# A change to a kernel

A Trainium2 kernel in Tile. Each change is traced through the code before it is run; then its result is given, and at the end why.

## The inputs

From the reference program:

~~~python
D_MODEL = 1024
BATCH = 1
SEQ = 1024
DEPTH = 2
MEM_LEN = 256
BRANCH_WIDTH = D_MODEL // 2
N_BRANCH = 3
DA_QK_DIM = 64
DA_V_DIM = 2 * DA_QK_DIM
DA_WIDTH = BRANCH_WIDTH
DA_HEADS = DA_WIDTH // DA_V_DIM
DA_QK_WIDTH = 2 * DA_HEADS * DA_QK_DIM
RW_HEAD = 64
RW_WIDTH = BRANCH_WIDTH
RW_HEADS = RW_WIDTH // RW_HEAD
RW_DECAY_LORA = 64
RW_AAA_LORA = 64
RW_SHIFT_WIDTH = 3 * RW_WIDTH + RW_DECAY_LORA + RW_AAA_LORA
MU_SPLITS = (RW_WIDTH, 2 * RW_WIDTH, 3 * RW_WIDTH, 3 * RW_WIDTH + RW_DECAY_LORA)
CA_HEADS = 4
CA_WIDTH = BRANCH_WIDTH
CA_HEAD_DIM = CA_WIDTH // CA_HEADS
ROPE_THETA = 500000.0
ROPE_FRAC = 4
Q_BLOCK = 128
NORM_EPS = 1e-6
GN_EPS = 64e-5
IN_SIZES = (
    DA_QK_WIDTH, DA_QK_WIDTH, DA_WIDTH, DA_WIDTH,
    RW_WIDTH, RW_WIDTH, RW_WIDTH, RW_DECAY_LORA, RW_AAA_LORA,
    RW_WIDTH,
    CA_WIDTH, CA_WIDTH,
    N_BRANCH * D_MODEL,
)
IN_WIDTH = sum(IN_SIZES)
IN_SPLITS = tuple(sum(IN_SIZES[:i + 1]) for i in range(len(IN_SIZES) - 1))
def setup_inputs(seed: int = 0) -> dict:
    key = jax.random.key(seed)
    ks = jax.random.split(key, 24)
    L = DEPTH
    n = lambda k, shape, s: s * jax.random.normal(k, shape, jnp.float32)
    return {
        'x': n(ks[0], (BATCH, SEQ, D_MODEL), 1.0),
        'mem': n(ks[1], (BATCH, MEM_LEN, D_MODEL), 1.0),
        'norm_g': 1.0 + n(ks[2], (L, D_MODEL), 0.05),
        'mem_norm_g': 1.0 + n(ks[3], (L, D_MODEL), 0.05),
        'w_in': n(ks[4], (L, D_MODEL, IN_WIDTH), D_MODEL ** -0.5),
        'w_mem_kv': n(ks[5], (L, D_MODEL, 2 * CA_WIDTH), D_MODEL ** -0.5),
        'da_q_norm': 1.0 + n(ks[6], (L, DA_QK_DIM), 0.05),
        'da_k_norm': 1.0 + n(ks[7], (L, DA_QK_DIM), 0.05),
        'da_lambda': n(ks[8], (L, 4, DA_QK_DIM), 0.1),
        'da_subln': 1.0 + n(ks[9], (L, DA_V_DIM), 0.05),
        'rw_mu': jax.random.uniform(ks[10], (L, RW_SHIFT_WIDTH), jnp.float32),
        'rw_w0': -3.0 + n(ks[11], (L, RW_WIDTH), 1.0),
        'rw_w_up': n(ks[12], (L, RW_DECAY_LORA, RW_WIDTH), 0.1),
        'rw_a0': n(ks[13], (L, RW_WIDTH), 0.1),
        'rw_a_up': n(ks[14], (L, RW_AAA_LORA, RW_WIDTH), RW_AAA_LORA ** -0.5),
        'rw_k_k': 0.85 + n(ks[15], (L, RW_WIDTH), 0.05),
        'rw_k_a': 1.0 + n(ks[16], (L, RW_WIDTH), 0.05),
        'rw_r_k': n(ks[17], (L, RW_HEADS, RW_HEAD), 0.1),
        'rw_ln_g': 1.0 + n(ks[18], (L, RW_WIDTH), 0.05),
        'rw_ln_b': n(ks[19], (L, RW_WIDTH), 0.02),
        'ca_q_norm': 1.0 + n(ks[20], (L, CA_HEAD_DIM), 0.05),
        'ca_k_norm': 1.0 + n(ks[21], (L, CA_HEAD_DIM), 0.05),
        'w_branch': n(ks[22], (L, N_BRANCH, BRANCH_WIDTH, D_MODEL), BRANCH_WIDTH ** -0.5),
        'w_out': n(ks[23], (L, D_MODEL, D_MODEL), D_MODEL ** -0.5),
    }
def setup_inputs(seed=0):
    import zlib
    import numpy as np
    out = dict(_drawn_inputs(seed))
    spreads = {}
    factors = {'mem_norm_g': 8.0,
     'da_q_norm': 3.146,
     'da_k_norm': 3.028,
     'da_lambda': 3.619,
     'da_subln': 3.262,
     'rw_a0': 3.156,
     'rw_k_k': 3.698,
     'rw_ln_b': 6.058,
     'ca_q_norm': 8.0,
     'ca_k_norm': 8.0}
    for name, (base, spread) in spreads.items():
        noise = np.random.default_rng([zlib.crc32(name.encode()), seed]).standard_normal(out[name].shape)
        drawn = base * np.exp(spread * noise) if base else spread * noise
        out[name] = __import__('jax').numpy.asarray(drawn.astype(out[name].dtype))
    for name, factor in factors.items():
        out[name] = (out[name] * factor).astype(out[name].dtype)
    return out
~~~

## The kernel

This version passes the check below. Parts that the changes do not touch are left out, as marked.

~~~python
import math
from contextlib import ExitStack
from itertools import islice
import numpy as np
import concourse.bass as bass
import concourse.tile as tile
from concourse import mybir
from concourse._compat import with_exitstack
F32 = mybir.dt.float32
F32R = mybir.dt.float32r
BF16 = mybir.dt.bfloat16
I32 = mybir.dt.int32
AF = mybir.ActivationFunctionType
ALU = mybir.AluOpType
AX = mybir.AxisListType
P = 128
S = 1024
D = 1024
DEPTH = 2
NK = D // P
M = 256
NT = S // P
C = 64
EPS = 1e-6
# ... lines 25 to 27 left out
T_DAQ, T_DAK, T_DAV, T_DAZ = 0, 4, 8, 12
# ... lines 29 to 31 left out
_sizes = dict(g=8, mg=8, mu=13, w0=4, a0=4, kk=4, ka=4, rk=4, lg=4, lb=4,
              caq=1, cak=1, daq=1, dak=1, sub=1)
PC, _o = {}, 0
for _k, _n in _sizes.items():
    PC[_k] = (_o, _o + _n)
    _o += _n
NPAR = _o
_csizes = dict(ident=128, bones=128, mask=128)
CC, _o = {}, 0
for _k, _n in _csizes.items():
    CC[_k] = (_o, _o + _n)
    _o += _n
NCON = _o
# ... lines 45 to 51 stand in the diff
def constants():
    c = np.zeros((P, NCON), np.float32)
    def part(name):
        return c[:, CC[name][0]:CC[name][1]]
    part("ident")[:] = np.eye(P)
    blk = np.arange(P) // 64
    part("bones")[:] = blk[:, None] == blk[None, :]
    att = np.zeros((P, 2 * S + P), np.float32)
    s = np.arange(64)[:, None]
    t = np.arange(64)[None, :]
    m = np.concatenate([s <= t, s < t], axis=1)
    part("mask")[:] = np.concatenate([m, m], axis=0)
    att[:, 2 * S:] = np.where(np.arange(P)[:, None] >= np.arange(P)[None, :], 0.0, NEG)
    inv = (np.float32(1.0) / (np.float32(500000.0) ** (np.arange(0, 16, 2, dtype=np.float32) / np.float32(16)))).astype(np.float32)
    ang = (np.arange(S, dtype=np.float32)[None, :] * inv[:, None]).astype(np.float32).astype(np.float64)
    att[:, :S] = 1.0
    for b in (0, 8, 64, 72):
        att[b:b + 8, :S] = np.cos(ang)
        att[b:b + 8, S:2 * S] = np.sin(ang) if b % 64 else -np.sin(ang)
    return c, att
def layout(inp):
# ... lines 73 to 79 left out
    def twice(a):
        return np.concatenate([a, a], axis=1)[:, :, None]
    lam = np.broadcast_to(f["da_lambda"].reshape(L, 1, 256), (L, P, 256))
    par = np.concatenate([
# ... lines 84 to 86 left out
        twice(f["da_q_norm"]), twice(f["da_k_norm"]), f["da_subln"][:, :, None]], axis=2)
# ... lines 88 to 103 left out
def trunk(ctx, tc, io, out, layers=DEPTH, dump=None):
    nc = tc.nc
    PSUM, DRAM = bass.MemoryType.PSUM, bass.MemoryType.DRAM
    cp = ctx.enter_context(tc.tile_pool(name="cp", bufs=1))
    lp = ctx.enter_context(tc.tile_pool(name="lp", bufs=1))
    hp = ctx.enter_context(tc.tile_pool(name="hp", bufs=1))
    wp = ctx.enter_context(tc.tile_pool(name="wp", bufs=2))
    tp = ctx.enter_context(tc.tile_pool(name="tp", bufs=2))
    dp = ctx.enter_context(tc.tile_pool(name="dp", bufs=1, space=DRAM))
    pj = ctx.enter_context(tc.tile_pool(name="pj", bufs=2, space=PSUM))
    pa = ctx.enter_context(tc.tile_pool(name="pa", bufs=2, space=PSUM))
    pu = ctx.enter_context(tc.tile_pool(name="pu", bufs=1, space=PSUM))
    pg = ctx.enter_context(tc.tile_pool(name="pg", bufs=3, space=PSUM))
# ... lines 117 to 135 left out
    def ttv(o, a, b, op, eng=None):
        (eng or nc.vector).tensor_tensor(o, a, b, op=op)
    def stt(o, a, s, b, op0, op1):
        nc.vector.scalar_tensor_tensor(o, a, s, b, op0=op0, op1=op1)
# ... lines 140 to 142 left out
    def rsqrt(o, ms, n, scale, eps, post=1.0, tag="rs"):
        v = tp.tile([P, 16], F32, name="rs_v", tag=tag + "_v")[:, :n]
        t = tp.tile([P, 16], F32, name="rs_t", tag=tag + "_t")[:, :n]
        i = tp.tile([P, 16], I32, name="rs_i", tag=tag + "_i")[:, :n]
        nc.vector.tensor_scalar(v, ms, scale, eps, op0=ALU.mult, op1=ALU.add)
        nc.vector.tensor_scalar(i, v.bitcast(I32), 1, None, op0=ALU.arith_shift_right)
        nc.vector.tensor_scalar(i, i, -1, 0x5F3759DF, op0=ALU.mult, op1=ALU.add)
        y = i.bitcast(F32)
        for k in range(3):
            ttv(t, y, y, ALU.mult)
            stt(t, t, -0.5, v, ALU.mult, ALU.mult)
            if k < 2:
                stt(y, t, 1.5, y, ALU.add, ALU.mult)
            else:
                stt(o, t, 1.5, y, ALU.add, ALU.mult)
        if post != 1.0:
            nc.vector.tensor_scalar(o, o, post, None, op0=ALU.mult)
    def weight(src, eng=None, wp=wp):
        raw = wp.tile([P, 8 * P], F32, name="w_raw", tag="w_raw", bufs=2)
# ... lines 162 to 174 left out
    def half(h):
        return slice(h * 512, h * 512 + 512)
    def project(h, l, j, take, eng=None):
        w = weight(io["w_in"][l, j], eng)
        for hf in range(2):
            ps = pj.tile([P, 512], F32, name="ps_pj", tag="pj")
            product(ps, w, h, NK, slice(0, P), half(hf))
            taken(take, hf, ps)
    later = []
    def taken(take, hf, ps):
        old = later[:]
# ... lines 186 to 189 left out
        for n, then in old:
# ... lines 191 to 195 left out
    def put_off(then, n=1):
        later.append((n, then))
    def in_steps(gen, n=2):
        def then():
            if next(gen, then) is not then:
                put_off(then, n)
        put_off(then)
    def run_later():
        while later:
            later.pop(0)[1]()
    def transpose(o, i):
        nc.tensor.transpose(o, i, ident)
    def token_sums(ps, sq, n, rhs, first=True, last=True):
# ... lines 209 to 212 left out
    def token_sums3(mp, ss, sq, rhs, bufs=2, eng=None):
# ... lines 214 to 217 left out
        def sums(first, ss=ss):
# ... lines 219 to 233 left out
    def pcol(l, name, i=0):
        return par[:, l, PC[name][0] + i:PC[name][0] + i + 1]
    y_d = dp.tile([3, 4, P, S], F32, name="y_d")
    z_d = dp.tile([3, 4, P, S], F32, name="z_d")
# ... lines 238 to 261 left out
        m = lp.tile([P, 13 + 8 + 8 + 4 + 8 + 8], F32, name="misc", tag="misc")
# ... lines 263 to 281 left out
        nc.vector.tensor_scalar(q["sub"], pc("sub"), 1.0 - lam_init, None, op0=ALU.mult)
# ... lines 283 to 288 left out
        nc.vector.tensor_reduce(e2, pr, axis=AX.X, op=ALU.add)
# ... lines 290 to 299 left out
    def memory_norm(kb, mp, mt):
# ... lines 301 to 307 left out
        ss = pg.tile([P, 512], F32, name="ps_ss", tag="g")
# ... lines 309 to 322 left out
    def memory_store(mp, l, kv, r2, gqk):
        for jj in range(2):
            sq = mp.tile([P, 512], F32, name="sq", bufs=2)
            nc.scalar.activation(sq, kv[:, jj * 2:jj * 2 + 2, :].rearrange("p j m -> p (j m)"), AF.Square)
            if jj == 0:
                first = sq
        yield
        ss = pg.tile([P, 512], F32, name="ps_ss", tag="g")
# ... lines 331 to 334 left out
        ttv(rv, ss[:, :8].rearrange("p (j t) -> p j t", t=2), r2[:, 2:4].unsqueeze(1).to_broadcast([P, 4, 2]), ALU.mult)
        rsqrt(r, r, 8, 1.0 / P, EPS)
        ttv(rv, rv, r2[:, 0:2].unsqueeze(1).to_broadcast([P, 4, 2]), ALU.mult)
        yield
        for jj in range(2):
            rb = pg.tile([P, 512], F32, name="ps_rb", tag="g")
            spread(rb, r[:, jj * 4:jj * 4 + 4], 4, 1)
            js = slice(jj * 2, jj * 2 + 2)
            stt(kv[:, js, :].rearrange("p j m -> p (j m)"), kv[:, js, :].rearrange("p j m -> p (j m)"),
                gqk[:, l:l + 1], rb, ALU.mult, ALU.mult)
            yield
        for j in range(4, 8, 2):
            pt = pg.tile([P, 512], F32, name="ps_t", tag="g")
            for t in range(4):
                transpose(pt[:, t * P:(t + 1) * P], kv[:, j + t // 2, (t % 2) * P:(t % 2) * P + P])
            kvt = kv[:, j:j + 2, :].rearrange("p j (t d) -> p j t d", t=2)
            for t in range(2):
                nc.scalar.activation(kvt[:, :, t, :], pt.rearrange("p (j t d) -> p j t d", j=2, t=2)[:, :, t, :], AF.Copy,
                                     scale=r2[:, t:t + 1])
        for j in (0, 4):
            nc.gpsimd.dma_start(kv_d[l, j:j + 4].rearrange("j p m -> p j m"), kv[:, j:j + 4, :])
    def take_silu(n, i):
        def take(hf, ps):
            th = tp.tile([P, 512], F32, name="z_t", tag="tb", bufs=TB)
            nc.scalar.activation(th, ps, AF.Tanh, scale=0.5)
            stt(th, th, 1.0, ps, ALU.add, ALU.mult)
            nc.gpsimd.dma_start(z_d[n, i][:, half(hf)], th)
        return take
    def take_gate(n, d):
        def take(hf, ps):
            tg = tp.tile([P, 512], F32, name="z_t", tag="tb", bufs=TB)
            nc.scalar.activation(tg, ps, AF.Tanh, scale=0.5)
            nc.gpsimd.dma_start(g_d[n, d][:, half(hf)], tg)
        return take
# ... lines 369 to 374 stand in the diff
        def steps(self, h, l):
            ahead = None
            for t, (j, take) in enumerate(self.items):
                w = ahead or weight(io["w_in"][l, j])
                ahead = weight(io["w_in"][l, self.items[t + 1][0]]) if t + 1 < len(self.items) else None
                for hf in range(2):
                    ps = pj.tile([P, 512], F32, name="ps_pj", tag="pj")
                    n = 0
                    for k in range(NK):
                        for a, b in ((0, 0), (0, 1), (1, 0)):
                            nc.tensor.matmul(ps, w[a][:, k, :], h[b][:, k, half(hf)],
                                             start=n == 0, stop=n == 3 * NK - 1)
                            n += 1
# ... lines 388 to 394 stand in the diff
                    next(self.gen)
        def until(self, n):
            while self.done < n:
                next(self.gen)
    def shifted(l, q, mp, mi, hf, ps, carry, o):
        m = mp.tile([P, 513], F32, name="sh_m", bufs=2)
        if hf == 0:
            nc.gpsimd.memset(m[:, 0:1], 0.0)
        else:
            nc.scalar.copy(m[:, 0:1], carry)
        nc.scalar.activation(m[:, 1:513], ps, AF.Identity, scale=pcol(l, "mu", mi))
        if hf == 0:
            nc.scalar.copy(carry, m[:, 512:513])
        stt(o, ps, q["omu"][:, mi:mi + 1], m[:, 0:512], ALU.mult, ALU.add)
    def lora_inputs(l, q, h, ch, mp):
        lw = [ch.tile([P, S], F32R, name=f"lw{i}") for i in range(2)]
        carry = mp.tile([P, 1], F32, name="carry", bufs=4)
        def take(hf, ps):
# ... lines 413 to 415 left out
            for i in range(2):
                a, b = (slice(0, 64), slice(64, 128))[::1 - 2 * i]
                nc.scalar.activation(lw[i][a, half(hf)], raw[a], AF.Copy)
                ttv(lw[i][b, half(hf)], raw[a], lw[i][a, half(hf)].bitcast(F32), ALU.subtract)
        project(h, l, T_LORA, take)
        return lw
    def lora_weights(l, mp):
# ... lines 423 to 426 left out
        for i in range(2):
            a, b = (slice(0, 64), slice(64, 128))[::1 - 2 * i]
            nc.scalar.activation(hi[i][a], raw[a], AF.Copy)
            nc.scalar.activation(hi[i][b], raw[a], AF.Copy)
# ... lines 431 to 433 left out
    def rwkv_project(l, q, h, mp, lora, lw, dc, p):
# ... lines 435 to 437 left out
        def tile(hf, n, shape=(P, 512), bufs=2):
            T[hf][n] = mp.tile(list(shape), F32, name="o_" + n, bufs=bufs)
            return T[hf][n]
# ... lines 441 to 469 left out
        def take_k(hf, ps):
# ... lines 471 to 477 left out
            def then():
                sums(hf == 0)
                rn = mp.tile([P, 8], F32, name="rn", bufs=2)
                nc.vector.tensor_scalar(rn, ss[:, hf * 8:hf * 8 + 8], 2.0, 2e-24, op0=ALU.mult, op1=ALU.max)
                nc.vector.reciprocal(rn, rn)
                b = tp.tile([P, 512], F32, name="spread", tag="ta", bufs=TA)
                nc.scalar.copy(b.rearrange("p (j f) -> p j f", f=C), rn.unsqueeze(2).to_broadcast([P, 8, C]))
                def then2():
                    rb = pg.tile([P, 512], F32, name="ps_rb", tag="g")
                    for j in range(4):
                        transpose(rb[:, j * P:(j + 1) * P], b[:, j * P:(j + 1) * P])
                    di, dd = t["dn"][:, :, 1:65], t["dd"]
                    ra, kb = tile(hf, "ra", (P, 8, P)), tile(hf, "kb", (P, 8, P), 1)
                    stt(ra[:, :, 64:128], c3(k), q["nkk"][:, p:p + 1], dd[:, :, 0:64], ALU.mult, ALU.mult)
                    stt(k, k, pcol(l, "kk", p), rb, ALU.mult, ALU.mult)
                    stt(k, t["ta"], 1.0, k, ALU.add, ALU.mult)
                    ttv(kb[:, :, 0:64], c3(t["kf"]), di, ALU.mult, nc.gpsimd)
                    ttv(kb[:, :, 64:128], c3(k), di, ALU.mult)
                    store(kb_d, kb.rearrange("p c t -> p (c t)"), hf)
                put_off(then2)
# ... lines 498 to 502 left out
        def take_r(hf, ps):
# ... lines 504 to 509 left out
            def then():
                pb = pg.tile([P, 512], F32, name="ps_bo", tag="g")
                nc.tensor.matmul(pb, bones, r, start=True, stop=True)
                ttv(t["v"], pb, t["v"], ALU.mult)
                store(bv_d, t["v"], hf)
            put_off(then)
        carry = {n: mp.tile([P, 1], F32, name="carry_" + n, bufs=2) for n in "kvr"}
        for hf in range(2):
            decay(hf)
        ss = pu.tile([P, 512], F32, name="ps_ss", tag="u")
        for t, take in ((T_RWK, take_k), (T_RWV, take_v), (T_RWR, take_r)):
            project(h, l, t + p, take)
    def rwkv_run(l, ch, dc, sts, fill):
# ... lines 523 to 531 left out
        def scores(x):
            x["sc"] = ch.tile([P, 4, 4, 2, P], F32, name="sc")
            for pr, hd, hc, _ in heads:
                ps = pg.tile([P, 512], F32, name="ps_sc", tag="g")
                for c in range(4):
                    nc.tensor.matmul(ps[:, c * P:(c + 1) * P], x["kb"][hc, pr, c, :], x["ra"][hc, pr, c, :],
                                     start=True, stop=True)
                ttv(x["sc"][:, pr, :, hd, :], ps.rearrange("p (n t) -> p n t", t=P),
                    mask.unsqueeze(1).to_broadcast([P, 4, P]), ALU.mult)
# ... lines 541 to 611 left out
        def chunk(x, a, c, n, yn):
# ... lines 613 to 622 left out
            if n < 15:
                d = pu.tile([P, 512], F32, name="ps_e", tag="u")
                for pr, hd, hc, cols in heads:
                    nc.tensor.matmul(d[hc, pr * 64:pr * 64 + 64], kn[:, pr, c, hc], vu[:, pr, c, hc], start=pr == 0, stop=True,
                                     skip_group_check=True)
# ... lines 628 to 638 left out
            for pr, hd, hc, cols in heads:
                nc.tensor.matmul(a[0:64, cols], sc[:, pr, c, hd, 0:64], vu[:, pr, c, hc], start=False, stop=True,
                                 skip_group_check=True)
# ... lines 642 to 654 left out
        def finish(yn, qt):
            for du in range(2):
                both = slice(du * 2, du * 2 + 2)
                zs = ch.tile([P, 2, 256], F32, name="rzs", bufs=2)
                bv = ch.tile([P, 2, 256], F32, name="rbv", bufs=2)
                nc.sync.dma_start(zs, z_d[1, both][:, :, qt * 256:qt * 256 + 256].rearrange("e p t -> p e t"))
                nc.sync.dma_start(bv, bv_d[qt][:, both])
                ps = pg.tile([P, 512], F32, name="ps_y", tag="g")
                for j in range(4):
                    p = du * 2 + j // 2
                    transpose(ps[:, j * P:(j + 1) * P], yn[:, j % 2, p * P:p * P + P])
                y = ch.tile([P, 2, 256], F32, name="ry", bufs=2)
                for e in range(2):
                    nc.scalar.activation(y[:, e, :], ps[:, e * 256:e * 256 + 256], AF.Identity,
                                         scale=pcol(l, "lg", du * 2 + e), bias=pcol(l, "lb", du * 2 + e))
                ttv(y, y, bv, ALU.add)
                ttv(y, y, zs, ALU.mult, nc.gpsimd)
                nc.gpsimd.dma_start(y_d[1, both][:, :, qt * 256:qt * 256 + 256].rearrange("e p t -> p e t"), y)
        x = load(0)
        fill(F_0)
        old = None
        for qt in range(4):
            scores(x)
            by_tokens(x)
            ahead = load(qt + 1) if qt < 3 else None
# ... lines 680 to 695 left out
            old = (yn, qt)
# ... lines 697 to 700 left out
    def cross_queries(mp):
        x = dict(q=mp.tile([P, S], F32, name="cq", bufs=3), es=mp.tile([P, NT], F32, name="ces", bufs=3))
        def take(hf, ps):
# ... lines 704 to 707 left out
            def then():
                if hf == 0:
                    x["ss"] = pu.tile([P, 512], F32, name="ps_ss", tag="u")
                sums(hf == 0, x["ss"][:, hf * 4:])
                if hf == 1:
                    rsqrt(x["es"], x["ss"][:, :NT], NT, 1.0 / P, EPS, post=P ** -0.5)
            put_off(then)
        return x, take
    def cross_run(mp, kT, vm, i, x, fill):
        zs = mp.tile([P, S], F32, name="zs", bufs=1)
        nc.sync.dma_start(zs, z_d[2, i])
        pT = [mp.tile([P, S], F32, name="dwT", bufs=2) for _ in range(2)]
        def scores(t2):
            ps = pg.tile([P, 512], F32, name="ps_c", tag="g")
            for u in range(2):
                t = t2 * 2 + u
                nc.tensor.matmul(ps[:, u * M:u * M + M], x["q"][:, t * P:t * P + P], kT[:, i, :], start=True, stop=True)
            mx = mp.tile([P, 2], F32, name="cmx", bufs=2)
            ls = mp.tile([P, 2], F32, name="cls", bufs=2)
            pv = ps.rearrange("p (u m) -> p u m", u=2)
            nc.vector.tensor_reduce(mx, pv, axis=AX.X, op=ALU.max)
            stt(mx, mx, -1.0, x["es"][:, t2 * 2:t2 * 2 + 2], ALU.mult, ALU.mult)
            e = mp.tile([P, 2, M], F32, name="ce", bufs=3)
            for u in range(2):
                t = t2 * 2 + u
                nc.scalar.activation(e[:, u, :], pv[:, u, :], AF.Exp, scale=x["es"][:, t:t + 1], bias=mx[:, u:u + 1],
                                     accum_out=ls[:, u:u + 1])
            nc.vector.reciprocal(ls, ls)
            for u in range(2):
                nc.vector.tensor_scalar(e[:, u, :], e[:, u, :], ls[:, u:u + 1], None, op0=ALU.mult)
            return e
        def turn(t2, e):
            pt = pa.tile([P, 512], F32, name="ps_t", tag="a")
            for u in range(2):
                for m in range(2):
                    transpose(pt[:, (m * 2 + u) * P:(m * 2 + u + 1) * P], e[:, u, m * P:m * P + P])
            for m in range(2):
                nc.vector.tensor_copy(pT[m][:, t2 * 256:t2 * 256 + 256], pt[:, m * 256:m * 256 + 256])
        ee = []
        for t2 in range(4):
            ee.append(scores(t2))
            fill(C_S)
            if t2:
                turn(t2 - 1, ee[t2 - 1])
                fill(C_T)
        fill(C_E)
        turn(3, ee[3])
        fill(C_E)
        for hf in range(2):
            ps = pg.tile([P, 512], F32, name="ps_o", tag="g")
            for m in range(2):
                nc.tensor.matmul(ps, vm[:, i, m, :], pT[m][:, half(hf)], start=m == 0, stop=m == 1)
# ... lines 760 to 784 stand in the diff
                rsqrt(r, ss[0][:, :16], 16, 1.0 / 64, EPS)
                bs = [spread_by_tokens(r[:, hf * 8:hf * 8 + 8], 4, 2) for hf in range(2)]
                def then():
                    for hf in range(2):
                        rb = pa.tile([P, 512], F32, name="ps_rb", tag="a")
                        for j in range(4):
# ... lines 791 to 800 stand in the diff
                    if hf == 0:
                        ss.append(pu.tile([P, 512], F32, name="ps_ss", tag="u"))
# ... lines 803 to 914 stand in the diff
            if (n, d) in early:
                tg = []
                for hf in range(2):
                    tg.append(tp.tile([P, 512], F32, name="tg", tag="tb" if hf else "ta", bufs=TB if hf else TA))
                    nc.sync.dma_start(tg[hf], g_d[n, d][:, half(hf)])
                return lambda: tg
            return lambda: project_gate(n, d)
        def project_gate(n, d):
            wg = weight(io["w_in"][l, T_GATE + n * 8 + d])
            tg = []
            for hf in range(2):
                ps = pj.tile([P, 512], F32, name="ps_pj", tag="pj")
                product(ps, wg, h, NK, slice(0, P), half(hf))
                tg.append(tp.tile([P, 512], F32, name="tg", tag="tb" if hf else "ta", bufs=TB if hf else TA))
                nc.scalar.activation(tg[hf], ps, AF.Tanh, scale=0.5)
            return tg
        def branch(si):
            if si < len(steps):
                return weight(io["w_branch"][l, steps[si][1], steps[si][2] // 2], wp=mp)
        ahead = [gate(*steps[0])]
        wnext = branch(0)
        for si, (ni, n, d) in enumerate(steps):
            if d == 0:
# ... lines 938 to 944 stand in the diff
                wb, wnext = wnext, branch(si + 2)
            if si + 1 < len(steps):
                ahead.append(gate(*steps[si + 1]))
            for hf, tg in enumerate(ahead.pop(0)()):
                pb = pg.tile([P, 512], F32, name="ps_b", tag="g")
                k3 = 0
                for i in range(4):
                    for a, b in ((0, yh), (0, yl), (1, yh)):
                        nc.tensor.matmul(pb, wb[a][:, i, (d % 2) * P:(d % 2) * P + P], b[i][:, half(hf)],
                                         start=k3 == 0, stop=k3 == 11)
                        k3 += 1
                if ni == 0:
                    stt(mg[:, d, half(hf)], tg, 1.0, pb, ALU.add, ALU.mult)
                else:
                    stt(tg, tg, 1.0, pb, ALU.add, ALU.mult)
                    ttv(mg[:, d, half(hf)], mg[:, d, half(hf)], tg, ALU.add)
    def project_out(l, mp, mg, hnext):
        last = l == layers - 1
        hh, hl = hnext
        for hf in range(2):
            for k in range(NK):
                split(hh[:, k, half(hf)], hl[:, k, half(hf)], mg[:, k, half(hf)], nc.vector)
        for hf in range(2):
            x1 = mp.tile([P, NK, 512], F32, name="x1", bufs=2)
            ss = pg.tile([P, 512], F32, name="ps_ss", tag="g")
            for d in range(NK):
                w = weight(io["w_out"][l, d], nc.vector)
                xo = mp.tile([P, 512], F32, name="xo", bufs=3)
                nc.sync.dma_start(xo, (io["xT"] if l == 0 else x_d)[d][:, half(hf)])
                n = 2 if last and hf == 1 and d == NK - 1 else 1
                for i in range(n):
                    toks = slice(i * 512 // n, (i + 1) * 512 // n)
                    at = slice(hf * 512 + toks.start, hf * 512 + toks.stop)
                    ps = pj.tile([P, 512], F32, name="ps_pj", tag="pj")[:, toks]
                    product(ps, w, hnext, NK, slice(0, P), at)
                    stt(x1[:, d, toks], ps, 0.25, xo[:, toks], ALU.mult, ALU.add)
# ... lines 981 to 996 left out
    class Halves:
        def __init__(self):
            self.t = {}
        def add(self, hf):
            self.t[hf] = hp.tile([P, NK, 512], F32R, name=f"hl{hf}", tag=f"hl{hf}")
# ... lines 1002 to 1007 left out
        for hf in range(2):
# ... lines 1009 to 1011 left out
        for hf in range(2):
# ... lines 1013 to 1016 left out
    def begin(kb):
        xs = [hp.tile([P, NK, 512], F32, name="x_0", tag="hl1")]
# ... lines 1019 to 1021 left out
        with tc.tile_pool(name="mem", bufs=1) as mm, tc.tile_pool(name="x0", bufs=2) as mp:
            with tc.high_priority(), tc.manual_schedule(
                    engines={mybir.EngineType.PE, mybir.EngineType.DVE, mybir.EngineType.Activation}):
                xs.append(mp.tile([P, NK, 512], F32, name="x_1", bufs=1))
                tiles = [(l, j) for l in range(layers) for j in range(8)]
                raws, ws, pss = {}, {}, {}
                def load(s):
                    raws[s] = wp.tile([P, 8 * P], F32, name="w_raw", tag="w_raw", bufs=2) if s % 3 < 2 else                         mp.tile([P, 8 * P], F32, name="m_raw", bufs=1)
# ... lines 1030 to 1044 left out
                def tile_product(s):
                    l, j = tiles[s]
                    w = [t.rearrange("p (k c) -> p k c", k=NK) for t in ws[s]]
                    pss[s] = (pg.tile([P, 512], F32, name="ps_m", tag="g") if s % 2 else
# ... lines 1049 to 1138 left out
                todo[14].append(lambda: rwz.append(weight(io["w_in"][0, T_RWZ], nc.vector)))
# ... lines 1140 to 1144 left out
                rwz.append(weight(io["w_in"][0, T_RWZ + 1], nc.vector))
# ... lines 1146 to 1150 left out
    kb = tc.tile_pool(name="kvb", bufs=1, side="right")
    kvb = kb.__enter__()
    h, store = begin(kvb)
    for l in range(layers):
# ... lines 1155 to 1157 left out
        def gate():
            g = queue.pop(0)
            early.add(g)
            return T_GATE + g[0] * 8 + g[1], take_gate(*g)
        dense = Dense(h, l)
        units = {}
        def lazy(*name):
            return lambda hf, ps: units[name](hf, ps)
        silus = [(T_CAZ + i, take_silu(2, i)) for i in range(4)] + [(T_DAZ + i, take_silu(0, i)) for i in range(4)]
        for i in range(EARLY):
            dense.add(*gate())
            if i % 3 == 0 and i:
                for _ in range(min(2, len(silus))):
                    dense.add(*silus.pop(0))
        assert not silus
        n_ca = []
        for i in range(4):
# ... lines 1175 to 1180 stand in the diff
                nc.gpsimd.memset(st, 0.0)
            dc = sp.tile([P, 4, 16], F32, name="dc")
            with tc.tile_pool(name="rwj", bufs=2) as mp:
                if l:
                    first_silus(h, [weight(io["w_in"][l, T_RWZ + p]) for p in range(2)])
                else:
                    in_steps(step for i in range(layers) for step in store(i))
                lora = lora_weights(l, mp)
                lw = lora_inputs(l, q, h, mp, mp)
                project(h, l, T_RWZ + 2, take_silu(1, 2))
                for p in range(4):
                    rwkv_project(l, q, h, mp, lora, lw, dc, p)
                project(h, l, T_RWZ + 3, take_silu(1, 3))
                run_later()
                if l == 0:
                    kb.__exit__(None, None, None)
            with tc.tile_pool(name="ch", bufs=1) as ch, tc.manual_schedule(engines={mybir.EngineType.PE}):
                dense.limit = n_ca[0] - 1
                rwkv_run(l, ch, dc, sts, dense.fill)
                dense.until(n_ca[0] - 1)
        with tc.tile_pool(name="kvp", bufs=1) as kp, tc.tile_pool(name="cap", bufs=2) as mp, \
                tc.manual_schedule(engines={mybir.EngineType.PE}):
# ... lines 1203 to 1207 left out
            for i in range(2):
                x, units["c", i] = cross_queries(mp)
                us.append(x)
                dense.until(n_ca[i])
            for i in range(4):
                if i < 2:
                    x, units["c", i + 2] = cross_queries(mp)
                    us.append(x)
                dense.limit = n_ca[i + 2]
# ... lines 1217 to 1223 stand in the diff
            nc.sync.dma_start(neg, io["att"][:, 2 * S:])
            identb = mp.tile([P, P], BF16, name="identb", bufs=1)
# ... lines 1226 to 1253 stand in the diff
                merge(l, h, mp, mg, early)
            if dump is not None and l == layers - 1:
                dump(nc, y_d=y_d, z_d=z_d, mg=mg)
            hn = new_h()
            with tc.tile_pool(name="oup", bufs=1) as mp:
                project_out(l, mp, mg, hn)
            h = hn
def kernel(**inputs):
    import concourse.bacc as _bacc
    from concourse.bass_utils import run_bass_kernel_spmd as _run
    nc = _bacc.Bacc("TRN2", target_bir_lowering=False, num_devices=1)
    arrays, io = {}, {}
    for name, a in layout(inputs).items():
        arrays[f"in_{name}_dram"] = a
        io[name] = nc.dram_tensor(f"in_{name}_dram", a.shape, F32, kind="ExternalInput").ap()
    out = nc.dram_tensor("out_0_dram", (NK, P, S), F32, kind="ExternalOutput").ap()
# ... lines 1270 to 1272 left out
    return np.ascontiguousarray(r.results[0]["out_0_dram"].reshape(D, S).T)[None]
~~~

## The check

Each version is built for the chip and then run in the instruction-level simulator with its race detector on. The run must end, and the outputs must be finite and agree with the reference within bounds. A version can fail by a data race, a semaphore race, a deadlock, NaN or inf, wrong values, a read of memory that it has not written, or a refusal by the build. The simulator fills memory that was never written with NaN and refuses most reads of bytes that still belong to an earlier tile. Tile gives a tile its slot at its first write; tiles of one tag take their slots in the order in which the code first writes them, while other ready work may be reordered; a deadlock over slots is found when the kernel is built.

## Change 1, to the kernel above

~~~diff
--- before.py
+++ after.py
@@ -45,7 +45,8 @@
 F_0, F_INV, F_H, F_U, F_S, F_END = 40, 147, (18, 8), 7, 6, 60
 EARLY = 15
 C_S, C_T, C_E = 7, 3, 6
-FD = (0, 1, 1, 1)
+D_A, D_B, D_C, D_T = (4, 5, 5, 6, 6, 6, 7, 7), (0, 0, 0, 0, 6, 6, 6, 6), (11, 11, 11, 10, 4, 4, 4, 4), (12, 6)
+L_SUM, L_RB, L_ROPE, L_V = 16, 20, 24, 8
 STEPS = [(n, d) for n in (1, 2, 0) for d in range(NK)]
 TA, TB = 2, 2
 ORDER = [s for s in STEPS[::2] + STEPS[1::2] if s[1]]
@@ -369,6 +370,7 @@
     class Dense:
         def __init__(self, h, l):
             self.items, self.done, self.limit, self.gen = [], 0, 0, self.steps(h, l)
+            self.n, self.due = 0, []
         def add(self, j, take):
             self.items.append((j, take))
             return len(self.items)
@@ -388,7 +390,16 @@
                             if n == 3 * NK:
                                 taken(take, hf, ps)
                                 self.done = t + hf
+                            self.n += 1
+                            while self.due and self.due[0][0] <= self.n:
+                                self.due.pop(0)[1]()
                             yield
+        def after(self, n, then):
+            self.due.append((self.n + n, then))
+            self.due.sort(key=lambda d: d[0])
+        def flush(self):
+            while self.due:
+                self.due.pop(0)[1]()
         def fill(self, n):
             for _ in range(n):
                 if self.done < self.limit:
@@ -760,25 +771,35 @@
             y = mp.tile([P, 512], F32, name="cy", bufs=2)
             ttv(y, ps, zs[:, half(hf)], ALU.mult)
             nc.gpsimd.dma_start(y_d[2, i][:, half(hf)], y)
-    def diff_prepare(l, q, mp, rope):
+    def diff_prepare(l, q, mp, rope, after):
         cos, sin, rot = rope
-        x = dict(es=mp.tile([P, NT, 2], F32, name="des", bufs=2), k=mp.tile([P, S], F32, name="dk", bufs=1),
-                 q=mp.tile([P, S], F32, name="dq", bufs=1), v=mp.tile([P, NT, P], F32, name="dv", bufs=2))
+        x = {}
+        shapes = dict(es=([P, NT, 2], 2), k=([P, S], 1), q=([P, S], 1), v=([P, NT, P], 3))
+        def tile(n):
+            if n not in x:
+                x[n] = mp.tile(shapes[n][0], F32, name="d" + n, bufs=shapes[n][1])
+            return x[n]
         def rotate(n):
             g = x[n]
             for c in (0, 64):
-                nc.sync.dma_start(rot[n][c:c + 8, :], g[c + 8:c + 16, :])
-                nc.sync.dma_start(rot[n][c + 8:c + 16, :], g[c:c + 8, :])
+                nc.sync.dma_start(rot[c:c + 8, :], g[c + 8:c + 16, :])
+                nc.sync.dma_start(rot[c + 8:c + 16, :], g[c:c + 8, :])
+            sns = []
             for hf in range(2):
-                sn = mp.tile([P, 512], F32, name="dsn", bufs=2)
-                ttv(sn, rot[n][:, half(hf)], sin[:, half(hf)], ALU.mult, nc.gpsimd)
-                ttv(g[:, half(hf)], g[:, half(hf)], cos[:, half(hf)], ALU.mult)
-                ttv(g[:, half(hf)], g[:, half(hf)], sn, ALU.add)
+                sns.append(mp.tile([P, 512], F32, name="dsn", bufs=2))
+                ttv(sns[hf], rot[:, half(hf)], sin[:, half(hf)], ALU.mult, nc.gpsimd)
+            def then():
+                for hf in range(2):
+                    ttv(g[:, half(hf)], g[:, half(hf)], cos[:, half(hf)], ALU.mult)
+                for hf in range(2):
+                    ttv(g[:, half(hf)], g[:, half(hf)], sns[hf], ALU.add)
+            after(L_ROPE, then)
         def taker(n):
-            g, ss = x[n], []
+            ss = []
             def rest():
+                g = x[n]
                 if n == "q":
-                    rsqrt(x["es"].rearrange("p t c -> p (t c)"), ss[0][:, :16], 16, 1.0 / 64, EPS, post=0.125)
+                    rsqrt(tile("es").rearrange("p t c -> p (t c)"), ss[0][:, :16], 16, 1.0 / 64, EPS, post=0.125)
                     rotate(n)
                     return
                 r = mp.tile([P, 16], F32, name="dkr", bufs=2)
@@ -791,10 +812,10 @@
                             transpose(rb[:, j * P:(j + 1) * P], bs[hf][:, j * P:(j + 1) * P])
                         ttv(g[:, half(hf)], g[:, half(hf)], rb, ALU.mult)
                     rotate(n)
-                put_off(then)
+                after(L_RB, then)
             def take(hf, ps):
                 sq = mp.tile([P, 512], F32, name="sq", bufs=2)
-                nc.scalar.activation(g[:, half(hf)], ps, AF.Identity, scale=pcol(l, "da" + n))
+                nc.scalar.activation(tile(n)[:, half(hf)], ps, AF.Identity, scale=pcol(l, "da" + n))
                 nc.scalar.activation(sq, ps, AF.Square)
                 sums = token_sums3(mp, None, sq, hindb)
                 def then():
@@ -803,112 +824,143 @@
                     sums(hf == 0, ss[0][:, hf * 8:])
                     if hf == 1:
                         rest()
-                put_off(then)
+                after(L_SUM, then)
             return take
         def take_v(hf, ps):
-            vt = mp.tile([P, 512], F32, name="dsn", bufs=2)
+            vt = mp.tile([P, 512], F32, name="dvt", bufs=1)
             nc.scalar.copy(vt, ps)
             def then():
                 pt = pa.tile([P, 512], F32, name="ps_t", tag="a")
                 for j in range(4):
                     transpose(pt[:, j * P:j * P + P], vt[:, j * P:j * P + P])
-                nc.scalar.copy(x["v"][:, hf * 4:hf * 4 + 4, :].rearrange("p t d -> p (t d)"), pt)
-            put_off(then)
+                nc.scalar.copy(tile("v")[:, hf * 4:hf * 4 + 4, :].rearrange("p t d -> p (t d)"), pt)
+            after(L_V, then)
         return x, dict(k=taker("k"), q=taker("q"), v=take_v)
-    def diff_run(l, q, te, mp, identb, negb, kl, i, x, beside):
-        qk, v, es = x, x["v"], x["es"]
-        zs = te.tile([P, S], F32, name="zs", bufs=1)
-        nc.sync.dma_start(zs, z_d[0, i])
+    def diff_split(mp, kl, x):
         qs = [mp.tile([P, S], F32R, name="dqs", bufs=2) for _ in range(2)]
         kh = [mp.tile([P, S], F32R, name="dkh", bufs=2) for _ in range(2)]
+        x["s"] = qs, kh
         rows = (slice(0, 64), slice(64, 128))
         for hf in range(2):
             hs = half(hf)
             for c in range(2):
+                a = rows[c]
+                nc.scalar.activation(qs[c][a, hs], x["q"][a, hs], AF.Copy)
+                nc.scalar.activation(kh[c][a, hs], x["k"][a, hs], AF.Copy)
+            for c in range(2):
                 a, b = rows[c], rows[1 - c]
-                nc.scalar.activation(qs[c][a, hs], qk["q"][a, hs], AF.Copy)
-                ttv(qs[c][b, hs], qk["q"][a, hs], qs[c][a, hs].bitcast(F32), ALU.subtract)
-                nc.scalar.activation(kh[c][a, hs], qk["k"][a, hs], AF.Copy)
-                nc.scalar.activation(kh[c][b, hs], qk["k"][a, hs], AF.Copy)
-                ttv(kl[c][a, hs], qk["k"][a, hs], kh[c][a, hs].bitcast(F32), ALU.subtract)
-        ov = te.tile([P, NT, P], F32, name="dov", bufs=1)
-        oss = te.tile([P, NT], F32, name="doss", bufs=2)
-        def scores(t):
+                ttv(qs[c][b, hs], x["q"][a, hs], qs[c][a, hs].bitcast(F32), ALU.subtract)
+                ttv(kl[c][a, hs], x["k"][a, hs], kh[c][a, hs].bitcast(F32), ALU.subtract)
+                nc.scalar.activation(kh[c][b, hs], x["k"][a, hs], AF.Copy)
+            yield
+    def diff_run(l, q, te, mp, identb, negb, kl, i, x, fill, tail, ahead):
+        (qs, kh), v, es = x["s"], x["v"], x["es"]
+        own = {}
+        def scores(t, c, ps1, upto):
             nk = (t + 1) * P
-            nb = 1 if nk <= 512 else 2
-            ee, ll = [], []
-            for c in range(2):
-                mx = mp.tile([P, 2], F32, name="dmx", bufs=4)
-                ls = mp.tile([P, 2], F32, name="dls", bufs=4)
-                pss = []
-                for b in range(nb):
-                    n = min(512, nk - b * 512)
-                    ps = pg.tile([P, 512], F32, name="ps_d", tag="g")
-                    last = b == nb - 1
-                    tok, key = slice(t * P, t * P + P), slice(b * 512, b * 512 + n)
-                    nc.tensor.matmul(ps[:, :n], qs[c][:, tok], kh[c][:, key], start=True, stop=False,
-                                     skip_group_check=True)
-                    nc.tensor.matmul(ps[:, :n], qs[c][:, tok], kl[c][:, key], start=False, stop=not last,
-                                     skip_group_check=True)
-                    if last:
-                        nc.tensor.matmul(ps[:, n - P:n], identb, negb, start=False, stop=True, skip_group_check=True)
-                    nc.vector.tensor_reduce(mx[:, b:b + 1], ps[:, :n], axis=AX.X, op=ALU.max)
-                    pss.append((ps, n))
-                if nb == 2:
-                    ttv(mx[:, 0:1], mx[:, 0:1], mx[:, 1:2], ALU.max)
-                stt(mx[:, 0:1], mx[:, 0:1], -1.0, es[:, t, c:c + 1], ALU.mult, ALU.mult)
-                e = mp.tile([P, S], F32, name="de", bufs=4)
-                for b, (ps, n) in enumerate(pss):
-                    nc.scalar.activation(e[:, b * 512:b * 512 + n], ps[:, :n], AF.Exp, scale=es[:, t, c:c + 1],
-                                         bias=mx[:, 0:1], accum_out=ls[:, b:b + 1])
-                if nb == 2:
+            for b in range(len(ps1), upto):
+                n = min(512, nk - b * 512)
+                ps = pg.tile([P, 512], F32, name="ps_d", tag="g")
+                last = (b + 1) * 512 >= nk
+                tok, key = slice(t * P, t * P + P), slice(b * 512, b * 512 + n)
+                nc.tensor.matmul(ps[:, :n], qs[c][:, tok], kh[c][:, key], start=True, stop=False, skip_group_check=True)
+                nc.tensor.matmul(ps[:, :n], qs[c][:, tok], kl[c][:, key], start=False, stop=not last,
+                                 skip_group_check=True)
+                if last:
+                    nc.tensor.matmul(ps[:, n - P:n], identb, negb, start=False, stop=True, skip_group_check=True)
+                if b == 0:
+                    own["mx", c] = mp.tile([P, 2], F32, name="dmx", bufs=4)
+                nc.vector.tensor_reduce(own["mx", c][:, b:b + 1], ps[:, :n], axis=AX.X, op=ALU.max)
+                ps1.append((ps, n))
+        def exps(t, c, pss):
+            mx, ls = own["mx", c], mp.tile([P, 2], F32, name="dls", bufs=4)
+            if len(pss) == 2:
+                ttv(mx[:, 0:1], mx[:, 0:1], mx[:, 1:2], ALU.max)
+            stt(mx[:, 0:1], mx[:, 0:1], -1.0, es[:, t, c:c + 1], ALU.mult, ALU.mult)
+            e = mp.tile([P, S], F32, name="de", bufs=4)
+            for b, (ps, n) in enumerate(pss):
+                nc.scalar.activation(e[:, b * 512:b * 512 + n], ps[:, :n], AF.Exp, scale=es[:, t, c:c + 1],
+                                     bias=mx[:, 0:1], accum_out=ls[:, b:b + 1])
+            return e, ls
+        def combine(t, ee, ll):
+            nk = (t + 1) * P
+            for ls in ll:
+                if nk > 512:
                     ttv(ls[:, 0:1], ls[:, 0:1], ls[:, 1:2], ALU.add)
-                ee.append(e)
-                ll.append(ls)
-            return ee, ll
-        def finish(t, ee, ll):
-            nk = (t + 1) * P
-            nb = 1 if nk <= 512 else 2
             cf = mp.tile([P, 2], F32, name="dcf", bufs=2)
             nc.vector.reciprocal(cf[:, 0:1], ll[0][:, 0:1])
             nc.vector.reciprocal(cf[:, 1:2], ll[1][:, 0:1])
             stt(cf[:, 1:2], cf[:, 1:2], ll[0][:, 0:1], q["nlam"], ALU.mult, ALU.mult)
             stt(ee[0][:, :nk], ee[1][:, :nk], cf[:, 1:2], ee[0][:, :nk], ALU.mult, ALU.add)
+            return t, ee[0], cf
+        def turn(t, e, cf):
             wT = mp.tile([P, NT, P], F32, name="dwT", bufs=2)
-            for b in range(nb):
+            for b in range(t // 4 + 1):
                 n = min(4, t + 1 - b * 4)
                 pt = pa.tile([P, 512], F32, name="ps_t", tag="a")
                 for j in range(n):
-                    transpose(pt[:, j * P:j * P + P], ee[0][:, (b * 4 + j) * P:(b * 4 + j + 1) * P])
+                    transpose(pt[:, j * P:j * P + P], e[:, (b * 4 + j) * P:(b * 4 + j + 1) * P])
                 dst = wT[:, b * 4:b * 4 + n, :].rearrange("p t k -> p (t k)")
-                if t % 2 == 0:
+                if b == 0:
                     nc.scalar.copy(dst, pt[:, :n * P])
                 else:
                     nc.vector.tensor_copy(dst, pt[:, :n * P])
+            return t, wT, cf
+        def values(t, wT, cf):
+            if t == 0:
+                own["ov"] = te.tile([P, NT, P], F32, name="dov", bufs=1)
+                own["oss"] = te.tile([P, NT], F32, name="doss", bufs=2)
+            ov, oss = own["ov"], own["oss"]
             po = pa.tile([P, 512], F32, name="ps_o", tag="a")
             for j in range(t + 1):
                 nc.tensor.matmul(po[:, :P], wT[:, j, :], v[:, j, :], start=j == 0, stop=j == t)
             nc.scalar.activation(ov[:, t, :], po[:, :P], AF.Identity, scale=cf[:, 0:1])
             jk = mp.tile([P, P], F32, name="djk", bufs=2)
             nc.scalar.activation(jk, ov[:, t, :], AF.Square, accum_out=oss[:, t:t + 1])
-        pend = []
+        old = None
         for t in range(NT):
-            pend.append((t, *scores(t)))
-            if t:
-                finish(*pend.pop(0))
-            if t == 2:
-                run_later()
-        finish(*pend.pop(0))
-        beside()
+            nb = t // 4 + 1
+            com = combine(*old) if old else None
+            p0, p1 = [], []
+            scores(t, 0, p0, nb)
+            e0, l0 = exps(t, 0, p0)
+            fill(D_A[t])
+            scores(t, 1, p1, 1)
+            if nb == 1:
+                e1, l1 = exps(t, 1, p1)
+            tur = turn(*com) if com else None
+            fill(D_B[t])
+            if nb == 2:
+                scores(t, 1, p1, 2)
+                e1, l1 = exps(t, 1, p1)
+            fill(D_C[t])
+            if t == 0 and tail:
+                tail()
+            if tur:
+                values(*tur)
+            old = t, (e0, e1), (l0, l1)
+        com = combine(*old)
+        splits = ahead()
+        next(splits, None)
+        fill(D_T[0])
+        tur = turn(*com)
+        fill(D_T[1])
+        values(*tur)
+        ov, oss = own["ov"], own["oss"]
         rsqrt(oss, oss, NT, 1.0 / P, EPS, tag="ds")
         ttv(ov, ov, oss.unsqueeze(2).to_broadcast([P, NT, P]), ALU.mult)
-        for hf in range(2):
-            pt = pa.tile([P, 512], F32, name="ps_t", tag="a")
-            for j in range(4):
-                transpose(pt[:, j * P:j * P + P], ov[:, hf * 4 + j, :])
-            y = te.tile([P, 512], F32, name="dy", bufs=2)
-            stt(y, pt, q["sub"], zs[:, half(hf)], ALU.mult, ALU.mult)
-            nc.gpsimd.dma_start(y_d[0, i][:, half(hf)], y)
+        next(splits, None)
+        def turning():
+            zs = te.tile([P, S], F32, name="zs", bufs=1)
+            nc.sync.dma_start(zs, z_d[0, i])
+            for hf in range(2):
+                pt = pa.tile([P, 512], F32, name="ps_t", tag="a")
+                for j in range(4):
+                    transpose(pt[:, j * P:j * P + P], ov[:, hf * 4 + j, :])
+                y = te.tile([P, 512], F32, name="dy", bufs=1)
+                stt(y, pt, q["sub"], zs[:, half(hf)], ALU.mult, ALU.mult)
+                nc.gpsimd.dma_start(y_d[0, i][:, half(hf)], y)
+        return turning
     def merge(l, h, mp, mg, early):
         steps = [(ni, n, d) for ni, n in enumerate((1, 2, 0)) for d in range(NK)]
         def gate(ni, n, d):
@@ -938,7 +990,7 @@
                 yh = [mp.tile([P, S], F32R, name="yh", bufs=4) for _ in range(4)]
                 yl = [mp.tile([P, S], F32R, name="yl", bufs=4) for _ in range(4)]
                 for i in range(4):
-                    yr = mp.tile([P, S], F32, name="yr", bufs=2)
+                    yr = mp.tile([P, S], F32, name="yr", bufs=4)
                     nc.sync.dma_start(yr, y_d[n, i])
                     split(yh[i], yl[i], yr, nc.vector)
             if d % 2 == 0:
@@ -1175,6 +1227,12 @@
             n_ca.append(dense.add(T_CAQ + i, lazy("c", i)))
         for i in range(2):
             n_ca.append(dense.add(*gate()))
+        n_da = {}
+        for n, i in [("v", 0), ("k", 0), ("q", 0), ("v", 1)] + [(n, i + (n == "v")) for i in range(1, 4) for n in "kqv"]:
+            if i < 4:
+                n_da[n, i] = dense.add({"v": T_DAV, "k": T_DAK, "q": T_DAQ}[n] + i, lazy(n, i))
+        for i in range(4):
+            n_all = dense.add(*gate())
         with tc.tile_pool(name="st", bufs=1) as sp:
             sts = [(sp.tile([P, 4, P], F32, name=f"st{i}"), sp.tile([P, 4, 64], F32, name=f"sk{i}")) for i in range(2)]
             for st, _ in sts:
@@ -1217,7 +1275,8 @@
                 cross_run(mp, kT, vm, i, us[i], dense.fill)
                 dense.until(n_ca[i + 2])
             run_later()
-        with tc.tile_pool(name="dte", bufs=1) as te, tc.tile_pool(name="atp", bufs=2) as mp:
+        with tc.tile_pool(name="dte", bufs=1) as te, tc.tile_pool(name="atp", bufs=2) as mp, tc.manual_schedule(
+                engines={mybir.EngineType.PE, mybir.EngineType.DVE, mybir.EngineType.Activation}):
             att = mp.tile([P, 2 * S], F32, name="att", bufs=1)
             nc.sync.dma_start(att, io["att"][:, :2 * S])
             neg = tp.tile([P, 512], F32, name="neg", tag="ta", bufs=TA)[:, :P]
@@ -1226,28 +1285,39 @@
             negb = mp.tile([P, P], BF16, name="negb", bufs=1)
             nc.scalar.copy(identb, ident)
             nc.scalar.copy(negb, neg)
-            rot = {n: mp.tile([P, S], F32, name="rot_" + n, bufs=1) for n in "kq"}
-            for n in "kq":
-                nc.gpsimd.memset(rot[n], 0.0)
+            rot = mp.tile([P, S], F32, name="rot", bufs=1)
+            nc.gpsimd.memset(rot, 0.0)
             rope = (att[:, :S], att[:, S:], rot)
             kl = [mp.tile([P, S], F32R, name=f"dkl{c}", bufs=1) for c in range(2)]
             for c, b in enumerate((slice(64, 128), slice(0, 64))):
                 nc.gpsimd.memset(kl[c][b, :].bitcast(F32), 0.0)
-            def prepare_head(i):
-                x, takes = diff_prepare(l, q, mp, rope)
-                for n, tl in (("v", T_DAV), ("k", T_DAK), ("q", T_DAQ)):
-                    project(h, l, tl + i, takes[n])
-                return x
-            def gates(n):
-                for _ in range(n):
-                    project(h, l, *gate())
-            unit = prepare_head(0)
-            gates(1)
-            run_later()
+            xs = []
             for i in range(4):
-                ahead = prepare_head(i + 1) if i < 3 else None
-                diff_run(l, q, te, mp, identb, negb, kl, i, unit, lambda: gates(FD[i]))
-                unit = ahead
+                x, takes = diff_prepare(l, q, mp, rope, dense.after)
+                xs.append(x)
+                for n in takes:
+                    units[n, i] = takes[n]
+            def ahead(i):
+                def splits():
+                    if i < 4:
+                        dense.until(n_da["q", i])
+                        dense.flush()
+                        yield from diff_split(mp, kl, xs[i])
+                return splits
+            dense.limit = n_all
+            dense.until(n_da["q", 0])
+            dense.fill(48)
+            first = ahead(0)()
+            next(first)
+            dense.fill(8)
+            next(first)
+            tail = None
+            for i in range(4):
+                fill = dense.fill if i < 3 else lambda n: dense.fill(int(n * 0.8))
+                tail = diff_run(l, q, te, mp, identb, negb, kl, i, xs[i], fill, tail, ahead(i + 1))
+            dense.until(n_all)
+            dense.flush()
+            tail()
         with tc.tile_pool(name="mgp", bufs=1) as mp1:
             mg = mp1.tile([P, NK, S], F32, name="mg")
             with tc.tile_pool(name="mep", bufs=1) as mp:
~~~

### Trace

1. Hunks in order.
   - `FD` goes; `D_A`..`D_T` (matmul counts) and `L_SUM`, `L_RB`, `L_ROPE`, `L_V` (delays) come.
   - `Dense` gains `n`, `due`, `after`, `flush`.
   - `diff_prepare` makes its tiles lazily (`dv` with 3 bufs), shares one `rot`, adds `dvt`, holds `dsn` until a delayed step, and uses `after` instead of `put_off`.
   - `diff_split` becomes a generator over `dqs`, `dkh`, `kl`.
   - `diff_run` is cut into scores, exps, combine, turn and values, with dense matmuls between, over pg "g" and pa "a". `dy` drops to 1 buf and the tail is deferred.
   - `yr` goes from 2 to 4 bufs.
   - `n_da` and four more gates join the dense list.
   - The attention pools are now manually scheduled on PE, DVE and Activation.

2. Dense bookkeeping. `add` returns t+1, and the second half of item t sets `self.done = t + hf`, which is t+1, so `until` stops exactly at the item's last matmul. Could a cross-phase fill enter v0 before `units["v", 0]` exists? The cross limit is at most `n_ca[5]`, and `fill` tests `self.done < self.limit`. Only v0's weight is prefetched there, from the outer pool, and no printed `weight` call stands between that and v0. `lazy(n, i)` looks up `(n, i)`, the key that `units[n, i]` stores. Gates: 15+2+4 = 21, against the old 15+2+1+3 = 21.

3. Order of deferred work. Let k's second half be taken at N.
   - k's sums run at N+16, the rb step at N+36, and the rope adds at N+60.
   - q's halves are taken at N+24 and N+48, its sums run at N+40 and N+64, and its rope at N+88.
   - Does q need `dsn` slots while k still holds both? q's `rotate` comes at N+64, after k's adds at N+60.
   - If `flush` comes at N+48, the list is sorted: k's rope at 60 precedes q's sums at 64, and q's nested rope is drained by the same `while`.
   - pu "u": k's `ss` is finished by `rsqrt` at N+16; q's is first written at N+40. One bank is enough.

4. Shared `rot`. k's DMAs write rows c..c+15, the gpsimd multiplies read them into `sns`, and only then does q's `rotate` write `rot` again. These are accesses to one tracked tile, so semaphores are generated. The rows outside 0..15 and 64..79 keep the memset zero. The delayed multiply by cos comes after the DMAs that read g, a WAR edge on g. Between the DMA and the multiply nothing printed changes g. Values are the same as before.

5. Single-buffered `dk` and `dq`: does head i+1's k get written before `diff_split` has read head i's? With DVE and Activation in code order that could be a slot deadlock.
   - Start: `until(q,0)`, then `fill(48)` finishes v1. Split half 0 is emitted, then 8 matmuls of k1, then split half 1. k1's first take is at matmul 24, so 8 is safe.
   - Head 0: D_A sums to 46, D_B to 24, D_C to 59, total 129. k1 stands at 8+129 = 137, meaning k1 and q1 are done and v2 is at 41. Split half 0 is emitted. `D_T` adds 18, so v2 is done and k2 is at 11. Split half 1 follows, and 11 is below 24.
   - Head 1: 11+129 = 140, v3 at 44; +18 leaves k3 at 14, again below 24.
   - Head 2: 14+129 = 143, so k3 and q3 are done and gates follow. Head 3: `i < 4` is false for `ahead(4)`, and `next(splits, None)` tolerates the empty generator.
   So no new `dk` write precedes the last read of the old one.

6. `dv`: v2 is at 41 inside head 0, past its first write at 23+8 = 31, while v0 is being read and v1 is waiting. That is three live tiles and three slots. v3's write falls in head 1, after head 0's `values(7)`. `dvt` is written at a take and read 8 matmuls later, while the next half is 24 away. `des` has two slots and es(i+2) is first written in head i+1. `x["v"]`, `x["es"]` and `x["s"]` are all set before `diff_run` reads them, because `ahead` does until, flush, split.

7. PSUM in `diff_run`. t=0: one pg bank for c=0, consumed by `exps`; one for c=1, consumed. t=4: nb=2, p0 takes two banks and `exps` frees them; p1 takes one bank, held over `turn` and `fill(D_B)`, then another. Does any fill callback ask for "g"? Those printed ask for "pj", "u" and "a". Each "a" tile is drained by the copy or multiply emitted right behind it. t=7: the same, with n=512 both times. Flags: t=3 gives 512 ≥ 512, last at b=0; t=4 gives b=0 not last, b=1 with n=128 and the mask at column 0. Each bank has its own start and stop, and dense groups interleave only in other banks.

8. SBUF slots in `diff_run`. `de` has 4: at t, `combine` has finished with old e1 and `turn` reads old e0; two new tiles make four, and the next reuse follows that turn. `dls` has 4, two old and two new. `dmx` has 4, read in the same t. `dcf` lives from combine to values of one trip. `dov` has one slot: head i+1 writes it in `values(0)` during t=1, while head i's `tail()` runs at t=0. `dy` with one slot waits for its own store DMA, which waits for nothing later. `own["ov"]` is captured in locals before `turning`.

9. Split. `qs[c][a]` is written before the subtraction reads it, and both of its inputs start on the same partition. `kh[c][b]` still copies k's rows a. `kl[c]` zeros are in the half complementary to a: c=0 clears 64..127. The next head's overwrite of `kl`, `dqs` and `dkh` follows `scores(7)` in code. Both slots of `dqs` are first written in order c=0, 1.

10. Spread tiles `bs` (helper left out, tag not seen) are held from N+16 to N+36, across q's take at N+24. The old `put_off(then)` also left them pending over a take. `token_sums3` is partly unseen; only one call is pending at a time (taken at 0, summed at 16, next at 24), inside two bufs.

11. Space. Attention pools: `dv` +4 KiB, `dvt` +2, one `rot` fewer -4, `dy` -2, net 0. Merge pool: +8 KiB. Its printed part is `mg` 32, yh/yl/yr 48 and branch weights about 24 (the split is unseen), or 104 KiB. The attention pools' printed tiles alone are att 8, qs/kh/kl 24, k/q 8, v 12, rot 4, de 16, dwT 8, dsn 4, dvt 2, sq 4, djk 1, te 10, or 101 KiB before `token_sums3`'s own buffers and small tiles. The two peaks are close, and the full total cannot be formed because the outer pools are partly unseen.

12. End. `until(n_all)`, `flush` and `tail()` drain everything before the pools close; merge reads `g_d` and `y_d` after those stores as tracked DRAM tiles.

13. Weighing. No fault was found. The riskiest new access is the next head's write of single-slot `dk` under fixed engine order; `D_T = (12, 6)` closes it, leaving the next k at matmul 8, 11 or 14 before its first take at 24. The remaining doubt is the merge pool's 8 KiB and the hidden helpers' slots. The forecast is a pass.

Verdict before the run: it passes the check (chance of passing: 80 in 100).

### Result

The version passed the check.

## Why change 1 passed

A near version deadlocked:

~~~text
DeadlockException: Deadlock detected!
Tile misc_12478 (needed by I-12479, InstTensorScalarPtr from kernel.py::272) is waiting for a slot of tag 'misc' (without tag= or offset=, a tile's tag is its name) of pool 'lp' (bufs=1); all of that tag's slots are held by misc_1033.
Tile zs_9339 (needed by I-9340, InstDMACopy from kernel.py::955) is waiting for a slot of tag 'zs' (without tag= or offset=, a tile's tag is its name) of pool 'dte' (bufs=1); all of that tag's slots are held by zs_8492.
[cut]
~~~

From that version to this one:

~~~diff
--- before.py
+++ after.py
@@ -46,5 +46,5 @@
 EARLY = 15
 C_S, C_T, C_E = 7, 3, 6
-D_A, D_B, D_C, D_T = (4, 5, 5, 6, 6, 6, 7, 7), (0, 0, 0, 0, 6, 6, 6, 6), (12, 12, 12, 11, 5, 5, 5, 5), (14, 14)
+D_A, D_B, D_C, D_T = (4, 5, 5, 6, 6, 6, 7, 7), (0, 0, 0, 0, 6, 6, 6, 6), (11, 11, 11, 10, 4, 4, 4, 4), (12, 6)
 L_SUM, L_RB, L_ROPE, L_V = 16, 20, 24, 8
 STEPS = [(n, d) for n in (1, 2, 0) for d in range(NK)]
@@ -1310,9 +1310,9 @@
             first = ahead(0)()
             next(first)
-            dense.fill(16)
+            dense.fill(8)
             next(first)
             tail = None
             for i in range(4):
-                fill = dense.fill if i < 3 else lambda n: dense.fill(int(n * 0.6))
+                fill = dense.fill if i < 3 else lambda n: dense.fill(int(n * 0.8))
                 tail = diff_run(l, q, te, mp, identb, negb, kl, i, xs[i], fill, tail, ahead(i + 1))
             dense.until(n_all)
~~~

The easiest place to break is the single slot of `dk`. PE, DVE and Activation run in code order here. If the dense stream reaches the next k item's first `take` (matmul 24) before `diff_split` has emitted its second half, the Activation write of the new `dk` waits for reads that stand behind it on the same engine.

The constants keep them apart. An item is 48 matmuls and a head's loop is 129. Starting from 8, `splits` begins 41 matmuls into v2, and `D_T = (12, 6)` brings k2 to 11 before the second half. One head later k3 is at 14.

The near version starts from 16, its loop is 137 and its `D_T` is 28. k2 is already at 9 when the first split half is emitted, then at 23 and 37. So its take at 24 falls inside `fill(D_T[1])`, before `next(splits, None)`.

The message names `zs` and `misc`, not `dk`. Both are likely downstream: the held `zs` is read in a `tail()` behind the block, and `misc` belongs to a later layer. The rule is the stated slot rule together with the code's manual order. The build finds the deadlock, so nothing reaches a chip.

The trace in hindsight. Step 5 decided it: it put the danger on single-slot `dk` and counted 8, 11 and 14 against 24, and all three recount correctly. One attribution, in step 13, was too narrow. Step 3's flush at N+48 is only a condition: in the code `dense.fill(48)` precedes the first flush, and the stated order holds either way. Step 10 rests on the left-out `spread_by_tokens` and `token_sums3`, and step 11 on left-out tiles and weight splits. The pass settles for this build that the 8 KiB more of `yr` fits and that the hidden helpers' slots do not deadlock. Step 13 named the right access but credited `D_T = (12, 6)` alone: the 8 comes from `dense.fill(8)`, and 11 and 14 also need that start and the shorter `D_C`. With the near version's start of 16 and loop of 137, `D_T = (12, 6)` would still bring k2 to 27, past its take at 24.

To carry over. When work is interleaved by matmul counts under a manual engine order, add up the counts to each point where a single-slot tile's last read is emitted, and check that the next tile's first write comes later, for every head.
